# A change to a kernel

A Trainium2 kernel in raw Bass. Each change is traced through the code before it is run; then its result is given, and at the end why.

## The inputs

From the reference program:

~~~python
D_MODEL = 1024
BATCH = 1
SEQ = 1024
DEPTH = 1
DEC_BATCH = 8
DEC_SEQ = 8
PAST_LEN = 8192
PAGE_SIZE = 128
D_MIX = D_MODEL
W_A = D_MIX // 2
W_B = D_MIX - W_A
H_A = 8
H_B = 8
HD_B = W_B // H_B
D_IN = 2 * W_A + 2 * W_B
D_FF = 4 * D_MODEL
CONV_A_WIDTH = 31
CONV_B_WIDTH = 4
RG_C = 8.0
EPS = 1e-6
kernel_name = "hymba_conformer_rglru_adaln_decoder_step"
_drawn_inputs = setup_inputs
def setup_inputs(seed: int = 0) -> dict:
    key = jax.random.key(seed)
    ks = jax.random.split(key, 40)
    f32 = jnp.float32
    def nrm(k, shape, scale):
        return jax.random.normal(k, shape, f32) * scale
    u = jax.random.uniform(ks[0], (DEPTH, W_B), f32, 0.9, 0.999)
    a_base = u ** (1.0 / RG_C)
    lru_lambda = jnp.log(a_base) - jnp.log1p(-a_base)
    return {
        "x_prompt": nrm(ks[1], (BATCH, SEQ, D_MODEL), 1.0),
        "x_sample": nrm(ks[2], (DEC_BATCH, DEC_SEQ, D_MODEL), 1.0),
        "c_prompt": nrm(ks[3], (BATCH, D_MODEL), 1.0),
        "c_sample": nrm(ks[4], (DEC_BATCH, D_MODEL), 1.0),
        "state_conv_a": nrm(ks[5], (DEPTH, DEC_BATCH, CONV_A_WIDTH - 1, W_A), 1.0),
        "state_conv_b": nrm(ks[6], (DEPTH, DEC_BATCH, CONV_B_WIDTH - 1, W_B), 1.0),
        "state_lru_h": nrm(ks[7], (DEPTH, DEC_BATCH, W_B), 0.5),
        "w_ada": nrm(ks[8], (DEPTH, D_MODEL, 6 * D_MODEL), D_MODEL ** -0.5),
        "b_ada": nrm(ks[9], (DEPTH, 6 * D_MODEL), 0.02),
        "g_mix": 1.0 + nrm(ks[10], (DEPTH, D_MODEL), 0.02),
        "w_in": nrm(ks[11], (DEPTH, D_MODEL, D_IN), D_MODEL ** -0.5),
        "b_in": nrm(ks[12], (DEPTH, D_IN), 0.02),
        "conv_a_w": nrm(ks[13], (DEPTH, CONV_A_WIDTH, W_A), CONV_A_WIDTH ** -0.5),
        "conv_a_b": nrm(ks[14], (DEPTH, W_A), 0.02),
        "ln_a_g": 1.0 + nrm(ks[15], (DEPTH, W_A), 0.02),
        "ln_a_b": nrm(ks[16], (DEPTH, W_A), 0.02),
        "conv_b_w": nrm(ks[17], (DEPTH, CONV_B_WIDTH, W_B), CONV_B_WIDTH ** -0.5),
        "conv_b_b": nrm(ks[18], (DEPTH, W_B), 0.02),
        "w_gate_a": nrm(ks[19], (DEPTH, H_B, HD_B, HD_B), HD_B ** -0.5),
        "b_gate_a": nrm(ks[20], (DEPTH, W_B), 0.02),
        "w_gate_x": nrm(ks[21], (DEPTH, H_B, HD_B, HD_B), HD_B ** -0.5),
        "b_gate_x": nrm(ks[22], (DEPTH, W_B), 0.02),
        "lru_lambda": lru_lambda,
        "w_out": nrm(ks[23], (DEPTH, D_MIX, D_MODEL), D_MIX ** -0.5),
        "g_ffn": 1.0 + nrm(ks[24], (DEPTH, D_MODEL), 0.02),
        "w_up": nrm(ks[25], (DEPTH, D_MODEL, D_FF), D_MODEL ** -0.5),
        "w_down": nrm(ks[26], (DEPTH, D_FF, D_MODEL), D_FF ** -0.5),
        "g_final": 1.0 + nrm(ks[27], (D_MODEL,), 0.02),
    }
def setup_inputs(seed=0):
    import zlib
    import numpy as np
    out = dict(_drawn_inputs(seed))
    spreads = {}
    factors = {'g_mix': 2.956,
     'conv_a_b': 8.0,
     'ln_a_g': 22.406,
     'ln_a_b': 23.601,
     'b_gate_a': 8.0,
     'b_gate_x': 8.0,
     'g_ffn': 3.649,
     'g_final': 9.787}
    for name, (base, spread) in spreads.items():
        noise = np.random.default_rng([zlib.crc32(name.encode()), seed]).standard_normal(out[name].shape)
        drawn = base * np.exp(spread * noise) if base else spread * noise
        out[name] = __import__('jax').numpy.asarray(drawn.astype(out[name].dtype))
    for name, factor in factors.items():
        out[name] = (out[name] * factor).astype(out[name].dtype)
    return out
~~~

## The kernel

This version passes the check below. Parts that the changes do not touch are left out, as marked.

~~~python
from contextlib import ExitStack
import concourse.bass as bass
from concourse import mybir
F32 = mybir.dt.float32
F32R = mybir.dt.float32r
ALU = mybir.AluOpType
ACT = mybir.ActivationFunctionType
AX = mybir.AxisListType
P = 128
D = 1024
KD = D // P
SEQ = 1024
NB, TB = 8, 8
SMP = NB * TB
TOK = SEQ + SMP
NT = SEQ // P + 1
WA = 512
J = WA // P
KA, KB = 31, 4
# ... lines 20 to 23 left out
NC = 3
CW = [CH, CH, TOK - 2 * CH]
PROMPT2 = SEQ - 2 * CH
HALF = SEQ // 2
GA_P = KA - 1 + SEQ
GA_S = KA - 1 + TB
GA_W = GA_P + NB * GA_S
RB_P = KB - 1 + SEQ
RB_S = KB - 1 + TB
RB_W = RB_P + NB * RB_S
STEPS_A = KA + 1
# ... lines 35 to 38 left out
N_PAR = C_CBW + KB * J
# ... lines 40 to 49 left out
W_OUT0 = 16
W_MLP0 = W_OUT0 + KD
def trunk(nc, x_prompt, x_sample, c_prompt, c_sample, state_conv_a, state_conv_b, state_lru_h,
# ... lines 53 to 56 left out
    with ctx:
# ... lines 58 to 75 left out
        caw = sb("caw", [P, KA * J])
# ... lines 77 to 91 left out
        raw = sb("raw", [P, 2, D])
        tail_b = sb("tail_b", [P, J, NB * (KB - 1)])
        tail_bp = sb("tail_bp", [P, J, KB - 1])
        rr = shared([("tail_a", [P, J, NB * (KA - 1)], F32)],
# ... lines 96 to 101 left out
        rx = shared([("conv_a_below", [P, J, TOK], F32), ("smp_prod", [P, 2, SMP, KA], F32)],
                    [("conv_a", [P, J, TOK], F32), ("gel", [P, J, TOK], F32)],
                    [("x2", [P, NT, D], F32)])
        conv_a, smp_prod, gel, x2 = rx["conv_a"], rx["smp_prod"], rx["gel"], rx["x2"]
        rh = shared([("ada0", [P, ADA0, KD, GW], F32)],
                    [("tmp_a", [P, KD, TOK], F32), ("tmp_b", [P, KD, TOK], F32)],
                    [("act_hi", [P, KD, TOK], F32R), ("act_lo", [P, KD, TOK], F32R)])
        ada0, act_hi, act_lo = rh["ada0"], rh["act_hi"], rh["act_lo"]
        tmp_a, tmp_b = rh["tmp_a"], rh["tmp_b"]
        rw = shared([("ld_sa", [120, 2, WA], F32), ("ld_c", [9, 2, D], F32),
                     ("ld_par", [P, 3, P], F32), ("ld_sb", [NB * (KB - 1), WA], F32)],
                    [("lru", [P, J, TOK], F32), ("ga", [P, J, GA_W], F32), ("rec", [P, J, RB_W], F32),
                     ("sg", [P, TOK], F32), ("ada_rows", [P, GW], F32),
                     ("tail_p", [P, J, KA - 1], F32)],
                    [("above_h", [P, J, TOK], F32), ("ada_h", [P, J, GA_W], F32R), ("ada_l", [P, J, RB_W], F32R)],
                    [("aw_hi", [P, 2, D], F32R), ("aw_lo", [P, 2, D], F32R)],
                    [("wb_hi", [P, KD, D], F32R), ("wb_lo", [P, KD, D], F32R)])
        ld_sa, ld_c, ld_par, ld_sb = (rw[n] for n in ("ld_sa", "ld_c", "ld_par", "ld_sb"))
        lru, ga, rec, sg, wb_hi, wb_lo = (rw[n] for n in ("lru", "ga", "rec", "sg", "wb_hi", "wb_lo"))
        tail_p = rw["tail_p"]
        cb = ga[:, :, 0:TOK]
        ada_rows, aw_hi, aw_lo = rw["ada_rows"], rw["aw_hi"], rw["aw_lo"]
        ada_h, ada_l = rw["ada_h"][:, :, KA - 1:KA - 1 + D], rw["ada_l"][:, :, KB - 1:KB - 1 + D]
        rg = shared([("gt_p", [P, D], F32), ("gt_s", [SMP, D], F32)],
                    [("wg", [P, 2, J, P], F32), ("rstd", [P, TOK], F32)])
        wg, rstd, gt_p, gt_s = rg["wg"], rg["rstd"], rg["gt_p"], rg["gt_s"]
# ... lines 128 to 143 left out
        act_ord, dve_ord = sem("act_ord"), sem("dve_ord")
# ... lines 145 to 156 left out
        hi_ready, lo_ready = sem("hi_ready"), sem("lo_ready")
        strip_a, strip_b = sem("strip_a"), sem("strip_b")
        evac_a, evac_b = sem("evac_a"), sem("evac_b")
        ga_ready, conva_tap, convb_tap = sem("ga_ready"), sem("conva_tap"), sem("convb_tap")
        smp_ready, smp_sum, smp_bias = sem("smp_ready"), sem("smp_sum"), sem("smp_bias")
        gated, tails = sem("gated"), sem("tails")
        st_tr, st_cp = sem("st_tr"), sem("st_cp")
        gate_a, gate_x = sem("gate_a"), sem("gate_x")
        a_done, th_done, q_done, m_done, h_done, yb_done = (
            sem(n) for n in ("a_done", "th_done", "q_done", "m_done", "h_done", "yb_done"))
        k_done = sem("k_done")
        mean_done, xc_done, sq_done, var_done, sd_done, xs_done, sig_done, ya_done = (
            sem(n) for n in ("mean_done", "xc_done", "sq_done", "var_done", "sd_done", "xs_done",
                             "sig_done", "ya_done"))
        yhi_done, ylo_done = sem("yhi_done"), sem("ylo_done")
        yah_done, yal_done, a2_done, hend_done = (sem(n) for n in ("yah_done", "yal_done", "a2_done", "hend_done"))
# ... lines 173 to 177 left out
        ga_s = ga[:, :, GA_P:GA_W].rearrange("p j (b s) -> p j b s", s=GA_S)
        caw_j = caw[:, :].rearrange("p (k j) -> p j k", j=J)
        prod_v = smp_prod[:, :, :, :].rearrange("p s (b t) k -> p s b t k", t=TB)
# ... lines 181 to 185 left out
        raw_k = raw[:, :, :].rearrange("p s (k n) -> p s k n", n=P)
# ... lines 187 to 189 left out
        a_t = [tmp_b[:, J + j, :] for j in range(J)]
        m_t = [tmp_a[:, J + j, :] for j in range(J)]
        g_t = [tmp_b[:, j, :] for j in range(J)]
        a2 = rstd
        gx_t = [tmp_a[:, j, :] for j in range(J)]
        xsq = lru
        LO_SLOT = (2, 3, 4, 7, 5, 6, 0, 1)
        def wait(eng, s, value):
            if not isinstance(value, int) or value > 0:
                eng.wait_ge(s, value)
# ... lines 200 to 215 left out
        def _(sp):
# ... lines 217 to 219 left out
            def load_piece(n_ge, slot, src, view):
                wait(sp, lo_ready, n_ge)
                dst = raw_k[:, slot, :, :] if view else raw[:, slot, :]
                sp.dma_start(dst, src).then_inc(raw_in[slot], 16)
            def load_ada(m, i):
                wait(sp, ada_lo, 4 * m + i - 1)
# ... lines 226 to 250 left out
            def load_late(a, i):
                wait(sp, late_used, 4 * (a - 1) + (0, 2, 1, 3)[i] + 1)
                at = (ADA0 + ADA_S + a) * GW + i * P
                sp.dma_start(ada_late[:, i, :, :], wada_v[:, :, at:at + P]).then_inc(late_in[i], 16)
            def load_out(k):
                load_piece(W_OUT0 + k - 1, k % 2, w_out[0, k * P:(k + 1) * P, :], False)
# ... lines 257 to 277 left out
            half_rows = 4 * (KA - 1)
            sp.wait_ge(st_cp, 5)
            sp.dma_start(ca_prompt[0, 0], stage[0:KA - 1, 2, :]).then_inc(staged_out, 16)
# ... lines 281 to 283 left out
            sp.dma_start(cb_prompt[0, 0], stage[64:64 + KB - 1, 2, :]).then_inc(staged_out, 16)
            sp.dma_start(cb_sample[0].rearrange("b s c -> (b s) c"),
                         stage[32:32 + NB * (KB - 1), 2, :]).then_inc(staged_out, 16)
# ... lines 287 to 312 left out
            sp.wait_ge(hi_ready, W_MLP0 + 8 * NBLK)
            sp.wait_ge(lo_ready, W_MLP0 + 8 * NBLK)
            sp.dma_start(raw[:, 0, :], g_final.partition_broadcast(P)).then_inc(gf_in, 16)
# ... lines 316 to 321 left out
        def _(pool):
# ... lines 323 to 328 left out
            pool.memset(ga[:, :, 0:KA - 1], 0.0).then_inc(ga_ready, 1)
            pool.memset(rec[:, :, 0:KB - 1], 0.0).then_inc(pool_set, 1)
            pool.memset(wg[:, :, :, :], 0.0).then_inc(pool_set, 1)
            def lo(n, slot, dst, hi):
                pool.wait_ge(hi_ready, n + 1)
                pool.tensor_tensor(dst, raw[:, slot, :], hi.bitcast(F32), ALU.subtract).then_inc(lo_ready, 1)
            def strip_lo(n, slot, used, count):
                wait(pool, used, count)
                lo(n, slot, w_lo[:, slot, :], w_hi[:, slot, :])
            def split_ada(q, slot):
                pool.wait_ge(ada_hi, q + 1)
                pool.tensor_tensor(aw_lo[:, slot, :], raw_ada[:, slot, :],
                                   aw_hi[:, slot, :].bitcast(F32), ALU.subtract).then_inc(ada_lo, 1)
            strip_lo(0, 0, strip_a, 0)
            strip_lo(1, 1, strip_b, 0)
            for p in range(KD):
                pool.wait_ge(mh_a, p + 1)
                k, cols, _ = unit(2 * p + 1)
                pool.tensor_tensor(act_lo[:, k, cols], xu[:, (2 * p + 1) % 4, :], act_hi[:, k, cols].bitcast(F32),
                                   ALU.subtract).then_inc(nlo_odd, 1)
            def product(j):
                pool.wait_ge(evac_b, NC * (j + 1))
                pool.wait_ge(evac_a, NC * (j + 1))
                pool.tensor_tensor(ga[:, j, KA - 1:GA_P], ga[:, j, KA - 1:GA_P], sg[:, 0:SEQ],
                                   ALU.mult).then_inc(ga_ready, 1)
                pool.tensor_tensor(ga_s[:, j, :, KA - 1:GA_S], ga_s[:, j, :, KA - 1:GA_S],
                                   sg[:, SEQ:TOK].rearrange("p (b t) -> p b t", t=TB),
                                   ALU.mult).then_inc(ga_ready, 1)
            def sample_taps(j, slot):
                pool.wait_ge(ga_ready, 2 * j + 3)
                wait(pool, smp_sum, j - 1)
                for t in range(TB):
                    last = pool.tensor_tensor(prod_v[:, slot, :, t, :], ga_s[:, j, :, t:t + KA],
                                              caw_j[:, bass.ds(j, 1), :].broadcast_to([P, NB, KA]), ALU.mult)
                last.then_inc(smp_ready, 1)
            def step(m):
                if m < 2 * J - 1:
                    strip_lo(2 * m + 2, 0, strip_a, NC * (m + 1))
                if 0 < m <= ADA_S:
                    split_ada(4 * m - 2, 0)
                    split_ada(4 * m - 1, 1)
                if m < 2 * J - 1:
                    strip_lo(2 * m + 3, 1, strip_b, NC * (m + 1))
                if m < ADA_S:
                    split_ada(4 * m, 0)
                if 0 < m < J:
                    product(m)
                if m < ADA_S:
# ... lines 377 to 382 stand in the diff
            sample_taps(0, 0)
            for m in range(1, J + 1):
                step(m)
            pool.wait_ge(ga_ready, 2 * J + 1)
            for j in range(J):
                pool.tensor_copy(tail_a[:, j, :].rearrange("p (b s) -> p b s", b=NB), ga_s[:, j, :, TB:GA_S])
            pool.tensor_copy(tail_p[:, :, :], ga[:, :, SEQ:GA_P]).then_inc(tails, 1)
            for m in range(J + 1, 2 * J - 1):
                step(m)
            pool.wait_ge(evac_a, (J + 2) * NC)
            pool.wait_ge(evac_b, (J + 2) * NC)
            for j in range(J):
                pool.tensor_copy(tail_b[:, j, :].rearrange("p (b s) -> p b s", b=NB), rec_s[:, j, :, TB:RB_S])
            pool.tensor_copy(tail_bp[:, :, :], rec[:, :, SEQ:RB_P]).then_inc(tails, 1)
            pool.wait_ge(tails, 2)
            def sample_gate(g, row0):
                for k in range(KD):
# ... lines 400 to 429 stand in the diff
                pool.tensor_copy(h_end[:, j, 1:9],
                                 m_t[j][:, SEQ:TOK].rearrange("p (b t) -> p b t", t=TB)[:, :, TB - 1]).then_inc(hend_done, 1)
            pool.wait_ge(late_mod, 1)
            sample_gate(1, M_GTF)
            pool.wait_ge(lo_ready, W_OUT0 + KD)
            lo(W_MLP0, 0, w_lo[:, 0, :], w_hi[:, 0, :])
            lo(W_MLP0 + 1, 1, w_lo[:, 1, :], w_hi[:, 1, :])
            def mlp(b, last):
                n = W_MLP0 + 2 + 8 * b
                pool.wait_ge(tile_done, NT * (b + 1))
                lo(n, 0, wb_lo[:, 0, :], wb_hi[:, 0, :])
                lo(n + 1, 1, wb_lo[:, 1, :], wb_hi[:, 1, :])
                strip_lo(n + 2, 0, up_done, 12 * b + 3)
                lo(n + 3, 1, wb_lo[:, 2, :], wb_hi[:, 2, :])
                lo(n + 4, 0, wb_lo[:, 3, :], wb_hi[:, 3, :])
                strip_lo(n + 5, 1, up_done, 12 * b + 6)
# ... lines 446 to 452 left out
        def _(act):
            ordered = [0]
            def own(ins):
                ordered[0] += 1
                ins.then_inc(act_ord, 1)
                act.wait_ge(act_ord, ordered[0])
# ... lines 459 to 471 left out
            load_rows(ld_par[0:KA * J, 1, :], conv_a_w[0].rearrange("k (j p) -> (k j) p", p=P), par_in)
# ... lines 473 to 480 left out
            def norm(n, t, src, junk, wait_free):
                wait_free()
                r = rows[t]
                own(act.activation(junk[0:r, 0:D], src[0:r, t, :], ACT.Square, accum_out=ssq[0:r, 0, t:t + 1]))
                act.activation(ssq[0:r, 1, t:t + 1], ssq[0:r, 0, t:t + 1], ACT.Sqrt, scale=1.0 / D,
                               bias=eps[0:r, :]).then_inc(std_done, 1)
            def modulate(n, t, scale, shift0, slot, lo_sem, free):
                hf = xn[:, slot, :].rearrange("p (k c) -> p k c", c=P)
                if t < NT - 1:
                    act.wait_ge(tr_done, n + 1)
                    wait(act, lo_sem, free)
# ... lines 492 to 499 left out
            def hi(n, slot, dst, loaded):
                act.wait_ge(raw_in[slot], loaded)
                act.activation(dst, raw[:, slot, :], ACT.Copy).then_inc(hi_ready, 1)
            def strip_hi(n, slot, used, count):
                wait(act, used, count)
# ... lines 505 to 513 left out
            def ada_split(m, i):
                q, slot = 4 * m + i, i % 2
                wait_apart(act, ada_in[slot], 16 * (2 * m + i // 2 + 1))
                wait(act, ada_used, q - 1)
# ... lines 518 to 522 left out
            def ada0_high(e):
                g, i = ADA_PLAIN + e // 4, e % 4
                act.wait_ge(ada0_in[g][i // 2], 16)
                wait(act, ada0_free, e - 3)
                act.activation(ada_h[:, e % 4, :], ada0[:, g, 2 * i:2 * i + 2, :].rearrange("p a b -> p (a b)"),
                               ACT.Copy).then_inc(ada0_hi, 1)
            def norm_x(t):
                norm(t, t, x2, sg, lambda: act.wait_ge(x_in[t], 16))
# ... lines 531 to 537 left out
            own(act.activation(sp[:, 0, :], par[:, C_LAM:C_LAM + J], ACT.Abs))
# ... lines 539 to 563 left out
            def unit_full(u):
                k, cols, bank = unit(u)
                act.wait_ge(xt_done, u + 1)
                wait(act, nlo_even, u // 2 - 1)
# ... lines 568 to 583 left out
            act.activation(act_hi[:, :, SEQ:TOK], xs, ACT.Copy).then_inc(mh_a, 1)
            def chunk_out(c, src_bank, dst_p, dst_s, func, bias, done):
                if c < 2:
                    act.activation(dst_p(c * CH, CH), ps[:, src_bank, 0:CH], func, bias=bias).then_inc(done, 1)
                else:
                    act.activation(dst_p(c * CH, PROMPT2), ps[:, src_bank, 0:PROMPT2], func, bias=bias)
                    act.activation(dst_s, ps[:, src_bank, PROMPT2:PROMPT2 + SMP].rearrange("p (b t) -> p b t", t=TB),
                                   func, bias=bias).then_inc(done, 1)
            def value_out(c, bank, j):
                chunk_out(c, bank, lambda o, w: ga[:, j, KA - 1 + o:KA - 1 + o + w], ga_s[:, j, :, KA - 1:GA_S],
                          ACT.Identity, par[:, bass.ds(C_BIN + j, 1)], evac_a)
            def gate_out(c, bank, j):
                chunk_out(c, bank, lambda o, w: sg[:, o:o + w], sg[:, SEQ:TOK].rearrange("p (b t) -> p b t", t=TB),
                          ACT.Sigmoid, par[:, bass.ds(C_BIN + J + j, 1)], evac_b)
            def rec_out(c, bank, j, done):
                chunk_out(c, bank, lambda o, w: rec[:, j, KB - 1 + o:KB - 1 + o + w], rec_s[:, j, :, KB - 1:RB_S],
                          ACT.Identity, par[:, bass.ds(C_BIN + 2 * J + j, 1)], done)
            def gelu_out(c, bank, j, done):
                chunk_out(c, bank, lambda o, w: gel[:, j, o:o + w],
                          gel[:, j, SEQ:TOK].rearrange("p (b t) -> p b t", t=TB), ACT.Gelu_apprx_tanh,
                          par[:, bass.ds(C_BIN + 3 * J + j, 1)], done)
            def step(m, out_a, out_b):
# ... lines 606 to 614 left out
                if m < 2 * J - 1:
                    act.wait_ge(raw_in[0], 16 * (m + 2))
                    act.activation(w_hi[:, 0, :], raw[:, 0, :], ACT.Copy).then_inc(hi_ready, 1)
# ... lines 618 to 623 left out
                if m < 2 * J - 1:
                    act.wait_ge(raw_in[1], 16 * (m + 2))
                    act.activation(w_hi[:, 1, :], raw[:, 1, :], ACT.Copy).then_inc(hi_ready, 1)
# ... lines 627 to 629 left out
            def glu_step(j):
                def out_b(c, bank):
                    if c == 0:
                        act.wait_ge(ga_ready, 2 * j + 1)
# ... lines 634 to 640 left out
            act.wait_ge(ga_ready, 1)
# ... lines 642 to 645 left out
            for s in range(2):
                act.wait_ge(raw_in[s], 32)
                act.activation(w_hi[:, s, :], raw[:, s, :], ACT.Copy).then_inc(hi_ready, 1)
            ada_split(0, 0)
            ada_split(0, 1)
            def rec_step(q):
                step(q + J, lambda c, bank: rec_out(c, bank, 2 * q, evac_a),
                     lambda c, bank: rec_out(c, bank, 2 * q + 1, evac_b))
            def deviation(c):
                t0, w = c * CH, CW[c]
                act.wait_ge(var_done, c + 1)
                act.activation(rstd[:, t0:t0 + w], ps[:, 5 + c, 0:w], ACT.Sqrt, bias=eps[:, :]).then_inc(sd_done, 1)
            def w_out_hi(k):
                hi(W_OUT0 + k, k % 2, wb_hi[:, k, :], 16 * ((W_OUT0 + k) // 2 + 1))
            def gelu_step(q, last):
                def out_a(c, bank):
                    if q == 0 and c == 0:
                        act.wait_ge(smp_sum, J)
                        for j in range(J):
                            out_s = conv_a[:, j, SEQ:TOK]
                            act.activation(out_s, out_s, ACT.Identity,
# ... lines 667 to 676 stand in the diff
            for j in range(1, J):
                glu_step(j)
            for q in range(J // 2):
                rec_step(q)
            gelu_step(0, False)
            gelu_step(1, True)
            act.wait_ge(k_done, 3 + 8)
            def gate_act(dst, bank, ready, j, g, done):
                act.wait_ge(ready, NC * j + 2)
                act.activation(dst[:, 0:2 * CH].rearrange("p (a b) -> p a b", b=CH), ps[:, bank:bank + 2, 0:CH], ACT.Tanh,
                               scale=0.5, bias=hb[:, g, j:j + 1]).then_inc(done, 2)
                act.wait_ge(ready, NC * j + 3)
                act.activation(dst[:, 2 * CH:TOK], ps[:, bank + 2, 0:CW[2]], ACT.Tanh,
                               scale=0.5, bias=hb[:, g, j:j + 1]).then_inc(done, 1)
            def recurrence(j):
                gate_act(m_t[j], 0, gate_a, j, 0, evac_a)
                act.wait_ge(evac_a, NC * (2 * J + j + 1))
                act.activation(a_t[j], m_t[j], ACT.Exp, scale=k4[:, 1, j:j + 1], bias=k4[:, 1, j:j + 1]).then_inc(a_done, 1)
                act.wait_ge(a_done, j + 1)
                act.activation(m_t[j], m_t[j], ACT.Tanh, scale=k4[:, 0, j:j + 1], bias=k4[:, 0, j:j + 1]).then_inc(th_done, 1)
                gate_act(gx_t[j], 3, gate_x, j, 1, evac_b)
# ... lines 698 to 701 left out
            act.wait_ge(q_done, 1)
            w_out_hi(4)
            recurrence(2)
            act.wait_ge(q_done, 2)
            w_out_hi(5)
            recurrence(3)
            def span(h):
                return slice(0, HALF) if h == 0 else slice(HALF, TOK)
            def roots(h):
                for j in range(J):
                    act.wait_ge(q_done, j + 1)
                    act.activation(m_t[j][:, span(h)], m_t[j][:, span(h)], ACT.Sqrt).then_inc(m_done, 1)
            def yb_hi(h, j):
# ... lines 715 to 719 left out
                if h == 1:
                    ins = act.activation(stk[:, J + j, 0:SMP], gel[:, j, SEQ:TOK], ACT.Copy)
                ins.then_inc(yhi_done, 1)
            def ya(h):
                act.wait_ge(xs_done, NC)
# ... lines 725 to 732 left out
                if h == 1:
                    ins = act.activation(stk[:, 0:J, 0:SMP], conv_a[:, :, SEQ:TOK], ACT.Copy)
# ... lines 735 to 743 left out
            def gates_out(first, bank_p, bank_s):
# ... lines 745 to 747 left out
                act.wait_ge(xs_done, NC)
# ... lines 749 to 752 left out
            act.wait_ge(st_tr, 6)
# ... lines 754 to 759 left out
            for t in range(NT):
# ... lines 761 to 767 left out
                def free():
                    act.wait_ge(rmw_done, t + 1)
                    wait(act, tr_done, t)
                norm(n, t, x2, xn[:, 0, :], free)
            modulate(NT - 1, NT - 1, sc_f, M_SHF, 1, nlo_done, 0)
            def mlp(b, last):
                n = W_MLP0 + 2 + 8 * b
                half = W_MLP0 // 2 + 1 + 4 * b
                def down(i, at, slot):
                    hi(n, slot, wb_hi[:, i, :], 16 * (half + at // 2 + 1))
                def strip(at, slot, count):
                    wait(act, up_done, count)
                    hi(n, slot, w_hi[:, slot, :], 16 * (half + at // 2 + 1))
                def relu_sq(i):
                    for c in range(NC):
# ... lines 783 to 785 left out
                        wait(act, r2_done, 12 * b + q - 1)
                        act.activation(r, ps[:, up_bank(i, c), 0:CW[c]], ACT.Relu).then_inc(up_evac, 1)
                        act.wait_ge(up_evac, 12 * b + q + 1)
                        if c < 2:
                            act.activation(wb_hi[:, FI + i, c * CH:(c + 1) * CH], r, ACT.Square).then_inc(ffhi_done, 1)
                        else:
                            act.activation(wb_hi[:, FI + i, c * CH:SEQ], r[:, 0:PROMPT2], ACT.Square)
# ... lines 793 to 814 left out
            for t in range(NT):
                r = rows[t]
                act.wait_ge(rmw_done, NT * (NBLK + 1) - NT + t + 1)
                own(act.activation(xn[0:r, 0, :], x2[0:r, t, :], ACT.Square, accum_out=ssq[0:r, 0, t:t + 1]))
# ... lines 819 to 821 left out
        def _(dve):
            ordered = [0]
            def own(ins):
                ordered[0] += 1
                ins.then_inc(dve_ord, 1)
                dve.wait_ge(dve_ord, ordered[0])
# ... lines 828 to 836 left out
            dve.tensor_copy(caw[:, :], ps[:, 1, P:P + KA * J]).then_inc(par_cp, 1)
            dve.tensor_copy(h0[:, :, :], ps[:, 1, 256:288].rearrange("p (b j) -> p b j", j=J)).then_inc(par_cp, 1)
            dve.tensor_copy(rec_s[:, :, :, 0:KB - 1],
                            ps[:, 1, 288:384].rearrange("p (j b s) -> p j b s", j=J, s=KB - 1)).then_inc(par_cp, 1)
            dve.wait_ge(c_cp, 1)
            dve.wait_ge(c_silu, 1)
            dve.tensor_tensor(stk[:, :, C_LO:C_LO + 9], c_t[:, :, :],
                              stk[:, :, 0:9].bitcast(F32), ALU.subtract).then_inc(c_cp, 1)
# ... lines 845 to 848 left out
            def scale_rows(n, t, src, dst):
                r = rows[t]
                dve.wait_ge(std_done, n + 1)
                own(dve.reciprocal(ssq[0:r, 2, t:t + 1], ssq[0:r, 1, t:t + 1]))
                dve.tensor_scalar(dst, src[0:r, t, :], ssq[0:r, 2, t:t + 1], None, ALU.mult).then_inc(xn_done, 1)
            def modulate(n, t, scale, shift0, slot, free, lo_sem):
                hf = xn[:, slot, :].rearrange("p (k c) -> p k c", c=P)
                dve.wait_ge(tr_done, n + 1)
                wait(dve, nhi_done, free)
# ... lines 858 to 864 left out
                else:
                    hs = hf[:, :, 0:SMP].rearrange("p k (b t) -> p k b t", t=TB)
                    src = ps[:, b:b + 2, :].rearrange("p a (k c) -> p (a k) c", c=P)[:, :, 0:SMP].rearrange(
                        "p k (b t) -> p k b t", t=TB)
                    for k in range(KD):
                        last = dve.tensor_tensor(hs[:, k], src[:, k],
                                                 scale[:, k, 1:9].unsqueeze(2).broadcast_to([P, NB, TB]), ALU.mult)
                    own(last)
                    for k in range(KD):
                        last = dve.tensor_tensor(hs[:, k], hs[:, k],
                                                 mod[:, shift0 + k, 1:9].unsqueeze(2).broadcast_to([P, NB, TB]), ALU.add)
# ... lines 876 to 878 left out
                dve.tensor_tensor(act_lo[:, :, cols], hf[:, :, 0:rows[t]], act_hi[:, :, cols].bitcast(F32),
                                  ALU.subtract).then_inc(lo_sem, 1)
            def ada0_low(e):
                g, i = ADA_PLAIN + e // 4, e % 4
                dve.wait_ge(ada0_hi, e + 1)
                dve.tensor_tensor(ada_l[:, e % 4, :], ada0[:, g, 2 * i:2 * i + 2, :].rearrange("p a b -> p (a b)"),
                                  ada_h[:, e % 4, :].bitcast(F32), ALU.subtract).then_inc(ada0_lo, 1)
# ... lines 886 to 894 left out
            own(dve.tensor_scalar(w_, u_, -1.0, None, ALU.add))
            own(dve.tensor_tensor(e_, e_, w_, ALU.subtract))
            own(dve.reciprocal(w_, u_))
            own(dve.tensor_tensor(e_, e_, w_, ALU.mult))
            own(dve.tensor_tensor(ln_, ln_, e_, ALU.add))
            own(dve.tensor_scalar(w_, par[:, C_LAM:C_LAM + J], -1.0, 0.0, ALU.mult, ALU.max))
            own(dve.tensor_tensor(ln_, ln_, w_, ALU.add))
# ... lines 902 to 907 left out
            for h in range(2):
                dve.wait_ge(sa_tr, h + 1)
                dve.tensor_copy(ga_s[:, :, 4 * h:4 * h + 4, 0:KA - 1],
                                ps[:, 2 + h, 0:480].rearrange("p (j b s) -> p j b s", j=J, s=KA - 1)).then_inc(sa_cp, 1)
# ... lines 912 to 920 left out
            def unit_full(u):
                k, cols, bank = unit(u)
                dve.wait_ge(xt_done, u + 1)
                wait(dve, nlo_odd, u // 2 - 1)
# ... lines 925 to 928 left out
            for p in range(KD):
# ... lines 930 to 937 left out
                dve.tensor_tensor(act_lo[:, k, cols], xu[:, 2 * p % 4, :], act_hi[:, k, cols].bitcast(F32),
                                  ALU.subtract).then_inc(nlo_even, 1)
# ... lines 940 to 944 left out
            for k in range(KD):
                last = dve.tensor_tensor(xs[:, k].rearrange("p (b t) -> p b t", t=TB), src[:, k].rearrange("p (b t) -> p b t", t=TB),
                                         sc_m[:, k, 1:9].unsqueeze(2).broadcast_to([P, NB, TB]), ALU.mult)
            own(last)
            for k in range(KD):
                last = dve.tensor_tensor(xs[:, k].rearrange("p (b t) -> p b t", t=TB), xs[:, k].rearrange("p (b t) -> p b t", t=TB),
                                         mod[:, M_SHM + k, 1:9].unsqueeze(2).broadcast_to([P, NB, TB]), ALU.add)
            last.then_inc(mf_d, 1)
            dve.wait_ge(mh_a, KD + 1)
            dve.tensor_tensor(act_lo[:, :, SEQ:TOK], xs, act_hi[:, :, SEQ:TOK].bitcast(F32),
                              ALU.subtract).then_inc(nlo_even, 1)
            def conv(src, src_s, width, taps, out, j, done, bias_col, base):
                out_s = out[:, j, SEQ:TOK].rearrange("p (b t) -> p b t", t=TB)
                for k in range(width):
                    w = taps(k)
                    win, win_s = src[:, j, k:k + SEQ], src_s[:, j, :, k:k + TB]
                    if k == 0:
                        bias = par[:, bass.ds(bias_col + j, 1)]
                        dve.tensor_scalar(out[:, j, 0:SEQ], win, w, bias, ALU.mult, ALU.add).then_inc(done, 1)
                        dve.tensor_scalar(out_s, win_s, w, bias, ALU.mult, ALU.add).then_inc(done, 1)
                    else:
                        dve.wait_ge(done, 2 * width * j + 2 * k - 1 + base)
                        dve.scalar_tensor_tensor(out=out[:, j, 0:SEQ], in0=win, scalar=w, in1=out[:, j, 0:SEQ],
# ... lines 968 to 972 left out
            def conv_a_tile(j):
                out, out_s, bias = conv_a[:, j, 0:SEQ], conv_a[:, j, SEQ:TOK], par[:, bass.ds(C_CAB + j, 1)]
                for k in range(KA):
                    w, win, a = caw[:, bass.ds(j + k * J, 1)], ga[:, j, k:k + SEQ], acc[k % 2]
                    if k == 0:
                        dve.tensor_scalar(a, win, w, bias, ALU.mult, ALU.add).then_inc(conva_tap, 1)
                    elif k == 1:
                        dve.tensor_scalar(a, win, w, None, ALU.mult).then_inc(conva_tap, 1)
                    else:
                        if k == KA // 2:
                            dve.wait_ge(smp_ready, j + 1)
                            dve.tensor_reduce(out_s, smp_prod[:, j % 2, :, :], AX.X, ALU.add).then_inc(smp_sum, 1)
                        dve.wait_ge(conva_tap, STEPS_A * j + k - 1)
                        dve.scalar_tensor_tensor(out=out if k == KA - 1 else a, in0=win, scalar=w, in1=a,
                                                 op0=ALU.mult, op1=ALU.add).then_inc(conva_tap, 1)
                dve.wait_ge(conva_tap, STEPS_A * j + KA)
# ... lines 989 to 999 stand in the diff
            dve.wait_ge(tails, 1)
            def over_tiles(ap, w):
                return ap.unsqueeze(1).broadcast_to([P, J, w])
            def centre(c):
                t0, w = c * CH, CW[c]
                dve.wait_ge(mean_done, c + 1)
                dve.tensor_tensor(conv_a[:, :, t0:t0 + w], conv_a[:, :, t0:t0 + w], over_tiles(ps[:, 2 + c, 0:w], w),
                                  ALU.subtract).then_inc(xc_done, 1)
            def square(c):
                t0, w = c * CH, CW[c]
                dve.wait_ge(xc_done, c + 1)
                dve.wait_ge(ada_used, 4 * ADA_S)
                dve.tensor_tensor(xsq[:, :, t0:t0 + w], conv_a[:, :, t0:t0 + w], conv_a[:, :, t0:t0 + w],
                                  ALU.mult).then_inc(sq_done, 1)
            for j in range(J):
                dve.wait_ge((evac_a, evac_b)[j % 2], NC * (J + 1 + j // 2))
                conv(rec, rec_s, KB, lambda k: par[:, C_CBW + j + k * J:C_CBW + j + k * J + 1], cb, j, convb_tap, C_CBB, 0)
                if j == 1:
                    for c in range(NC):
                        centre(c)
                    for c in range(NC):
                        square(c)
            def normalise(c):
                t0, w = c * CH, CW[c]
                dve.wait_ge(sd_done, c + 1)
                own(dve.reciprocal(rstd[:, t0:t0 + w], rstd[:, t0:t0 + w]))
                dve.tensor_tensor(conv_a[:, :, t0:t0 + w], conv_a[:, :, t0:t0 + w], over_tiles(rstd[:, t0:t0 + w], w),
                                  ALU.mult).then_inc(xs_done, 1)
            def gated_input(j):
# ... lines 1029 to 1035 stand in the diff
            half_rows = 4 * (KA - 1)
# ... lines 1037 to 1057 stand in the diff
                if h == 0:
                    own(dve.memset(m_t[j][:, 0:1], 1.0))
                else:
                    own(dve.tensor_tensor(h0_a[:, :], firsts(a_t[j]), h0[:, :, j], ALU.mult))
                    own(dve.memset(firsts(a_t[j]), 0.0))
                own(dve.scalar_tensor_tensor(out=g_t[j][:, at], in0=m_t[j][:, at], scalar=0.5, in1=g_t[j][:, at],
                                             op0=ALU.mult, op1=ALU.mult))
                if h == 1:
                    dve.scalar_tensor_tensor(out=g_t[j][:, HALF:HALF + 1], in0=a_t[j][:, HALF:HALF + 1],
                                             scalar=h_mid[:, j:j + 1], in1=g_t[j][:, HALF:HALF + 1],
                                             op0=ALU.mult, op1=ALU.add)
                    own(dve.tensor_tensor(firsts(g_t[j]), firsts(g_t[j]), h0_a[:, :], ALU.add))
                dve.tensor_tensor_scan(m_t[j][:, at], a_t[j][:, at], g_t[j][:, at], 0.0, ALU.mult,
                                       ALU.add).then_inc(h_done, 1)
                dve.wait_ge(h_done, J * h + j + 1)
                if h == 0:
                    dve.tensor_copy(h_mid[:, j:j + 1], m_t[j][:, HALF - 1:HALF])
                dve.tensor_tensor(gel[:, j, at], m_t[j][:, at], gel[:, j, at], ALU.mult).then_inc(yb_done, 1)
            def ya_lo(h):
                at = slice(h * HALF, (h + 1) * HALF)
                dve.wait_ge(yah_done, h + 1)
                ins = dve.tensor_tensor(act_lo[:, 0:J, at], conv_a[:, :, at], act_hi[:, 0:J, at].bitcast(F32), ALU.subtract)
                if h == 1:
                    ins = dve.tensor_tensor(stk[:, 0:J, SMP:P], conv_a[:, :, SEQ:TOK],
                                            stk[:, 0:J, 0:SMP].bitcast(F32), ALU.subtract)
                ins.then_inc(yal_done, 1)
            def yb_lo(h, j):
                at = slice(h * HALF, (h + 1) * HALF)
                dve.wait_ge(yhi_done, J * h + j + 1)
                ins = dve.tensor_tensor(act_lo[:, J + j, at], gel[:, j, at], act_hi[:, J + j, at].bitcast(F32),
                                        ALU.subtract)
                if h == 1:
                    ins = dve.tensor_tensor(stk[:, J + j, SMP:P], gel[:, j, SEQ:TOK], stk[:, J + j, 0:SMP].bitcast(F32),
                                            ALU.subtract)
# ... lines 1092 to 1097 stand in the diff
            for j in range(J):
                recur(1, j)
            ya_lo(1)
            for j in range(J):
                yb_lo(1, j)
            dve.wait_ge(late_used, 4 * LATE)
            b_late = par[:, C_BADA + ROW_L:C_BADA + 48].unsqueeze(2).broadcast_to([P, 48 - ROW_L, 9])
            dve.tensor_tensor(mod[:, ROW_L:48, :], ps[:, 7, 0:9 * (48 - ROW_L)].rearrange("p (r c) -> p r c", c=9),
                              b_late, ALU.add).then_inc(late_mod, 1)
            dve.wait_ge(ada_evac, ADA0 + ADA_S)
            dve.wait_ge(late_mod, 1)
            scales(sc_f, M_SCF, C_GFFN)
            def add_tile(t, bank, first):
                src = ps[:, bank:bank + 2, :].rearrange("p a b -> p (a b)")
                if t < NT - 1:
                    dve.tensor_tensor(src, src, gt_p[:, :], ALU.mult).then_inc(gated, 1)
# ... lines 1114 to 1125 left out
            for t in range(NT):
# ... lines 1127 to 1132 left out
                wait(dve, tr_done, t)
                scale_rows(n, t, x2, xn[0:rows[t], 0, :])
            modulate(NT - 1, NT - 1, sc_f, M_SHF, 1, NT - 1, nlo_done)
            def squares(b):
                for q in range(12):
# ... lines 1138 to 1145 left out
                    ins = dve.tensor_tensor(wb_lo[:, FI + i, cols], f[:, 0:n], wb_hi[:, FI + i, cols].bitcast(F32),
                                            ALU.subtract)
                    if c == 2:
                        ins = dve.tensor_tensor(stk[:, i, SMP:P], f[:, PROMPT2:CW[c]], stk[:, i, 0:SMP].bitcast(F32),
                                                ALU.subtract)
# ... lines 1151 to 1164 left out
            def final(t):
                r = rows[t]
                dve.wait_ge(std_done, 2 * NT + t + 1)
                own(dve.reciprocal(ssq[0:r, 2, t:t + 1], ssq[0:r, 1, t:t + 1]))
                dve.scalar_tensor_tensor(out=x2[0:r, t, :], in0=x2[0:r, t, :], scalar=ssq[0:r, 2, t:t + 1],
                                         in1=raw[0:r, 0, :], op0=ALU.mult, op1=ALU.mult).then_inc(fin_y, 1)
# ... lines 1171 to 1175 left out
        def _(pe):
# ... lines 1177 to 1247 left out
            nc.tensor.transpose(ps[:, 1, P:P + KA * J], ld_par[0:KA * J, 1, :], ident[0:KA * J, 0:KA * J])
# ... lines 1249 to 1294 left out
            def var_a(c):
                pe.wait_ge(sq_done, c + 1)
                if c == 1:
                    pe.wait_ge(ada_evac, ADA0 + ADA_S)
                if c == 0:
                    pe.wait_ge(conva_tap, STEPS_A * J)
                mean(c, 5 + c, lambda j: xsq[:, j, c * CH:c * CH + CW[c]], var_done)
            def step(m, last=False):
                for s, done in ((0, strip_a), (1, strip_b)):
                    pe.wait_ge(hi_ready, 2 * m + s + 1)
                    pe.wait_ge(lo_ready, 2 * m + s + 1)
                    for c in range(NC):
                        out, count = ((evac_b, NC * m - 1), (evac_b, NC * m), (evac_a, NC * m + 1),
                                      (evac_a, NC * m + 2), (evac_a, NC * m + 3), (evac_b, NC * m + 1))[3 * s + c]
                        wait(pe, out, count)
                        strip(s, (s + c) % 2, c, done)
                        if isinstance(m, int) and s == 0 and c == 0 and 2 <= m <= ADA_S + 1:
                            group_turn(ADA0 + m - 2, 7, 0)
                        if isinstance(m, int) and c > 0 and m <= ADA_S:
# ... lines 1314 to 1321 stand in the diff
                ada(i, 6, aw_hi[:, i % 2, :], aw_lo[:, i % 2, :], ada_used)
            def first_step():
                for u in range(4, 14):
                    turn_unit(u)
                for c in range(NC):
                    pe.wait_ge(nlo_even, (4, 8, 9)[c])
                    pe.wait_ge(nlo_odd, (4, 8, 8)[c])
                    for s, done in ((0, strip_a), (1, strip_b)):
                        if c == 0:
                            pe.wait_ge(hi_ready, s + 1)
                            pe.wait_ge(lo_ready, s + 1)
                        strip(s, 2 * c + s, c, done)
                        if c == 0 and s == 0:
                            turn_unit(14)
                            turn_unit(15)
                            turn_samples()
                pe.wait_ge(evac_a, NC)
# ... lines 1339 to 1347 left out
            def turn_state(n, bank, r, src):
                wait(pe, st_cp, n)
                for j in range(J):
                    last = nc.tensor.transpose(ps[0:r, bank, j * P:(j + 1) * P], src(j), ident[:, :])
                last.then_inc(st_tr, 1)
            def recurrent_gates(j):
                pe.wait_ge(convb_tap, 2 * KB * (j + 1))
                for g, done, out in ((0, gate_a, evac_a), (1, gate_x, evac_b)):
# ... lines 1356 to 1370 left out
            pe.wait_ge(evac_a, 2 * J * NC)
            pe.wait_ge(evac_b, 2 * J * NC)
            recurrent_gates(0)
            pe.wait_ge(tails, 1)
            pe.wait_ge(sd_done, NC)
            turn_state(0, 6, KA - 1, lambda j: tail_p[:, j, :])
            recurrent_gates(1)
            late_piece(0)
            turn_state(1, 6, 4 * (KA - 1), lambda j: tail_a[:, j, 0:120])
            recurrent_gates(2)
            late_piece(1)
            turn_state(2, 6, 4 * (KA - 1), lambda j: tail_a[:, j, 120:240])
            recurrent_gates(3)
            pe.wait_ge(tails, 2)
            turn_state(3, 6, KB - 1, lambda j: tail_bp[:, j, :])
            late_piece(2)
            turn_state(4, 6, NB * (KB - 1), lambda j: tail_b[:, j, :])
# ... lines 1388 to 1400 left out
            pe.wait_ge(evac_a, 3 * J * NC)
            pe.wait_ge(evac_b, 3 * J * NC)
            pe.wait_ge(st_cp, 5)
            pe.wait_ge(tails, 3)
            gates(M_GTM, 4, 2)
            def tile_product(t, bank, n_k, act_k, ready, slots, middle=None):
                for k in range(n_k):
# ... lines 1408 to 1410 left out
                    halves = [(ps[:, bank + h, :], wb_hi[:, k, h * 512:(h + 1) * 512],
                               wb_lo[:, slots[k], h * 512:(h + 1) * 512]) for h in range(2)]
# ... lines 1413 to 1425 left out
            def w_out_ready(k):
                pe.wait_ge(hi_ready, W_OUT0 + k + 1)
                pe.wait_ge(lo_ready, W_OUT0 + k + 1)
            for t in range(NT):
# ... lines 1430 to 1439 left out
                tile_product(t, out_bank(t), KD,
                             lambda k: (act_hi[:, k, t * P:(t + 1) * P], act_lo[:, k, t * P:(t + 1) * P]),
                             w_out_ready if t == 0 else lambda k: None, LO_SLOT,
                             (lambda: turn(2, 2, xn[:, 0, :])) if t == 4 else None)
                if t == 1:
# ... lines 1445 to 1447 left out
                    last.then_inc(st_tr, 1)
# ... lines 1449 to 1456 left out
            def mlp(b, first):
                n = W_MLP0 + 8 * b
                for i in range(FI):
                    at = (0, 1, 4, 7)[i]
                    pe.wait_ge(hi_ready, n + at + 1)
                    pe.wait_ge(lo_ready, n + at + 1)
                    if i == 1:
                        pe.wait_ge(rmw_done, NT * b + NT - 1)
                    for c in range(NC):
# ... lines 1466 to 1472 left out
                        wait(pe, up_evac, 12 * b + 3 * i + c - 5)
                        strip(i % 2, up_bank(i, c), c, up_done)
                if first:
                    pe.wait_ge(up_evac, 12)
                    pe.wait_ge(tails, 4)
                    gates(M_GTF, 6, 4)
                    pe.wait_ge(gt_cp, 4)
                for t in range(NT):
# ... lines 1481 to 1483 left out
                    def ready(k):
                        if t == 0:
                            pe.wait_ge(hi_ready, n + (3, 4, 6, 7)[k])
                            pe.wait_ge(lo_ready, n + (3, 4, 6, 7)[k])
# ... lines 1488 to 1490 left out
                    tile_product(t, 6 if t % 2 == 0 else 4, FI,
                                 lambda k: (wb_hi[:, FI + k, t * P:(t + 1) * P], wb_lo[:, FI + k, t * P:(t + 1) * P]),
# ... lines 1493 to 1502 left out
_OUTS = [(1, SEQ, D), (NB, TB, D), (1, 1, KA - 1, WA), (1, 1, KB - 1, WA), (1, 1, WA),
         (1, NB, KA - 1, WA), (1, NB, KB - 1, WA), (1, NB, WA)]
# ... lines 1505 to 1519 left out
~~~

## The check

Each version is built for the chip and then run in the instruction-level simulator with its race detector on. The run must end, and the outputs must be finite and agree with the reference within bounds. A version can fail by a data race, a semaphore race, a deadlock, NaN or inf, wrong values, a read of memory that it has not written, or a refusal by the build. The simulator fills memory that was never written with NaN and refuses most reads of bytes that still belong to an earlier tile.

## Change 1, to the kernel above

~~~diff
--- before.py
+++ after.py
@@ -377,6 +377,7 @@
                     split_ada(4 * m + 1, 1)
                 if 0 < m < J:
                     sample_taps(m, m % 2)
+            product(0)
             step(0)
             pool.wait_ge(sa_cp, 2)
             pool.wait_ge(xt_done, 2 * KD + 1)
@@ -400,30 +401,12 @@
                     last = pool.tensor_copy(gt_tok[:, g, k, :].rearrange("p (b t) -> p b t", t=TB),
                                             mod[:, row0 + k, 1:9].unsqueeze(2).broadcast_to([P, NB, TB]))
                 last.then_inc(tails, 1)
-            def w_out_lo(k):
-                pool.wait_ge(lo_ready, W_OUT0 + k)
-                lo(W_OUT0 + k, k % 2, wb_lo[:, LO_SLOT[k], :], wb_hi[:, k, :])
-            pool.wait_ge(convb_tap, 2 * KB * J)
-            pool.wait_ge(var_done, NC)
-            w_out_lo(0)
-            w_out_lo(1)
-            pool.wait_ge(xs_done, NC)
-            for j in range(J):
-                if j == 1:
-                    pool.wait_ge(st_tr, 1)
-                w_out_lo(j + 2)
-                pool.wait_ge(a_done, j + 1)
-                wait(pool, q_done, j)
-                pool.tensor_tensor(a2[:, :], a_t[j], a_t[j], ALU.mult).then_inc(a2_done, 1)
             pool.wait_ge(st_tr, 3)
             pool.wait_ge(ada_tr, ADA0 + ADA_S)
             pool.wait_ge(ada_evac, ADA0 + ADA_S)
             sample_gate(0, M_GTM)
             pool.wait_ge(evac_a, 2 * J * NC)
             pool.wait_ge(evac_b, 2 * J * NC)
-            pool.wait_ge(q_done, J)
-            w_out_lo(6)
-            w_out_lo(7)
             for j in range(J):
                 pool.wait_ge(h_done, J + j + 1)
                 pool.tensor_copy(h_end[:, j, 0:1], m_t[j][:, SEQ - 1:SEQ])
@@ -667,10 +650,11 @@
                                            bias=par[:, C_CAB + j:C_CAB + j + 1]).then_inc(smp_bias, 1)
                     gelu_out(c, bank, 2 * q, evac_a)
                 def out_b(c, bank):
-                    gelu_out(c, bank, 2 * q + 1, evac_b)
                     if last and c == 0:
                         for n in range(NC):
                             deviation(n)
+                    gelu_out(c, bank, 2 * q + 1, evac_b)
+                    if last and c == 0:
                         w_out_hi(0)
                         w_out_hi(1)
                 step(q + J + J // 2, out_a, out_b)
@@ -989,11 +973,6 @@
                 dve.tensor_tensor(out, out, acc[1], ALU.add).then_inc(conva_tap, 1)
                 dve.wait_ge(conva_tap, STEPS_A * (j + 1))
             dve.wait_ge(sa_cp, 2)
-            dve.wait_ge(evac_a, NC)
-            dve.wait_ge(evac_b, NC)
-            dve.tensor_tensor(ga[:, 0, KA - 1:GA_P], ga[:, 0, KA - 1:GA_P], sg[:, 0:SEQ], ALU.mult).then_inc(ga_ready, 1)
-            dve.tensor_tensor(ga_s[:, 0, :, KA - 1:GA_S], ga_s[:, 0, :, KA - 1:GA_S],
-                              sg[:, SEQ:TOK].rearrange("p (b t) -> p b t", t=TB), ALU.mult).then_inc(ga_ready, 1)
             with dve.Fori(0, J) as j:
                 dve.wait_ge(ga_ready, 2 * j + 3)
                 conv_a_tile(j)
@@ -1029,7 +1008,9 @@
                 dve.wait_ge(evac_b, NC * (2 * J + j + 1))
                 dve.scalar_tensor_tensor(out=g_t[j], in0=gx_t[j], scalar=1.0, in1=cb[:, j, :], op0=ALU.add,
                                          op1=ALU.mult)
-                dve.wait_ge(a2_done, j + 1)
+                dve.wait_ge(a_done, j + 1)
+                wait(dve, q_done, j)
+                own(dve.tensor_tensor(a2[:, :], a_t[j], a_t[j], ALU.mult))
                 dve.wait_ge(th_done, j + 1)
                 dve.scalar_tensor_tensor(out=m_t[j], in0=a2[:, :], scalar=1.0, in1=m_t[j], op0=ALU.add,
                                          op1=ALU.mult).then_inc(q_done, 1)
@@ -1037,21 +1018,35 @@
             def staged(n, dst, r):
                 dve.wait_ge(st_tr, n + 1)
                 dve.tensor_copy(dst, ps[0:r, 6, :]).then_inc(st_cp, 1)
-            for c in range(NC):
-                normalise(c)
+            def w_out_lo(k):
+                dve.wait_ge(lo_ready, W_OUT0 + k)
+                dve.wait_ge(hi_ready, W_OUT0 + k + 1)
+                dve.tensor_tensor(wb_lo[:, LO_SLOT[k], :], raw[:, k % 2, :], wb_hi[:, k, :].bitcast(F32),
+                                  ALU.subtract).then_inc(lo_ready, 1)
+            normalise(0)
+            dve.wait_ge(convb_tap, 2 * KB * J)
+            dve.wait_ge(tails, 2)
+            w_out_lo(0)
+            normalise(1)
+            w_out_lo(1)
+            normalise(2)
+            dve.wait_ge(xs_done, NC)
             staged(0, stage[0:KA - 1, 2, :], KA - 1)
+            w_out_lo(2)
             gated_input(0)
             staged(1, stage[0:half_rows, 0, :], half_rows)
+            w_out_lo(3)
             gated_input(1)
             staged(2, stage[0:half_rows, 1, :], half_rows)
+            w_out_lo(4)
             gated_input(2)
             staged(3, stage[64:64 + KB - 1, 2, :], KB - 1)
+            w_out_lo(5)
             gated_input(3)
             staged(4, stage[32:32 + NB * (KB - 1), 2, :], NB * (KB - 1))
             def firsts(ap):
                 return ap[:, SEQ:TOK].rearrange("p (b t) -> p b t", t=TB)[:, :, 0]
             dve.wait_ge(q_done, J)
-            dve.wait_ge(a2_done, J)
             def recur(h, j):
                 at = slice(0, HALF) if h == 0 else slice(HALF, TOK)
                 dve.wait_ge(m_done, J * h + j + 1)
@@ -1092,6 +1087,8 @@
                 ins.then_inc(ylo_done, 1)
             for j in range(J):
                 recur(0, j)
+                if j in (1, 3):
+                    w_out_lo(6 + j // 2)
             ya_lo(0)
             for j in range(J):
                 yb_lo(0, j)
@@ -1314,8 +1311,8 @@
                             ada_piece(m - 1, 2 * s + c - 1)
                         if isinstance(m, int) and m == 2 * J - 2 and s == 1:
                             mean_a(c)
-                        if last and 1 <= 3 * s + c <= NC:
-                            var_a(3 * s + c - 1)
+                        for n in ((), (0,), (1, 2))[c] if last and s == 0 else ():
+                            var_a(n)
             def ada_piece(m, i):
                 pe.wait_ge(ada_hi, 4 * m + i + 1)
                 pe.wait_ge(ada_lo, 4 * m + i + 1)
~~~

### Trace

1. The diff, in order.
 a. Pool: `product(0)` is inserted before `step(0)`. It touches `ga`, `ga_s`, `sg`, `evac_a`, `evac_b`, `ga_ready`.
 b. Pool loses `w_out_lo(0..7)`, the four `a2` products, and waits on `convb_tap`, `var_done`, `xs_done`, `st_tr` 1, `a_done`, `q_done`.
 c. ACT: the three `deviation(n)` calls go before `gelu_out` in the last step. They touch `rstd`, banks 5 to 7, `sd_done`.
 d. DVE loses the tile 0 product and its two evac waits.
 e. DVE: `gated_input` computes `a2` itself.
 f. DVE: `w_out_lo` is woven among `normalise`, `staged` and `gated_input`; `a2_done` goes.
 g. DVE: `w_out_lo(6)` follows `recur(0, 1)`, `w_out_lo(7)` follows `recur(0, 3)`.
 h. PE: `var_a(0)` after s=0, c=1; `var_a(1)`, `var_a(2)` after s=0, c=2.

2. Product 0, counts. The Pool memset gives `ga_ready` 1 and the two products give 2 and 3. The DVE waits `2 * j + 3` = 3 at j=0, `sample_taps(0, 0)` waits 3, and ACT's `glu_step(1)` waits `2 * j + 1` = 3 before rewriting `sg`. For j=1 Pool brings 5, which matches. All increments now come from one engine.

3. Product 0, deadlock? It waits `evac_a` and `evac_b` >= 3. Those need the first strips, which need `hi_ready` and `lo_ready` 1 and 2 and `nlo_odd`; `strip_lo(0..1)` and the `nlo_odd` loop precede on Pool. The DVE's `nlo_even` 9 comes before its conv loop. ACT's `ga_ready` 1 is the memset. The next Pool wait was `strip_a` 3 anyway. Closed by that order.

4. Product 0, memory. It writes `ga_s[..., KA-1:]`, while the DVE's state copy writes `0:KA-1`, so they are disjoint; the taps, which read both, come after `pool.wait_ge(sa_cp, 2)`. The removed DVE waits are carried by `ga_ready` 3, since Pool saw both evacs first. All operands are SBUF, legal for GpSimd, which per the Trainium skill cannot touch PSUM.

5. Does moving the deviations block PE and ACT? They need `var_done` 3 before `evac_b` moves for c=0. Previously `var_a(2)` came after strip s=1, c=0. Now the tuple gives () at c=0, (0,) at c=1, (1, 2) at c=2, only for s=0. All three are issued before the strip that starts `out_b`. With m=7, strip s=1, c=2 waits `evac_b` 22, which is after the deviations, and their sources precede it.

6. What does `var_a(2)` need? `sq_done` 3. The DVE squares at j=1, after `evac_b` 15 (step 4) and `mean_done` 3 (step 6). Neither depends on step 7. Banks 5+c: `var_a(0)` waits for all of `conva_tap`, and `var_a(1)` waits `ada_evac` before banks 6 and 7, with `var_a(2)` behind it on PE. The later gates wait `evac_b` 24, after the deviations on ACT. No new bank overlap.

7. `a2` on the DVE. `a2 = rstd`. The old reader is `normalise(2)`; `dve.wait_ge(xs_done, NC)` precedes `gated_input(0)`. Each later write waits `q_done` j, which is the previous read of `a2`. The read follows `own(...)`, so the same-engine read-after-write has its semaphore, which the Trainium skill's VectorE page requires. `a_done` j+1 covers `a_t`. No printed line still waits on `a2_done`.

8. Layout for `w_out_lo`, in floats per partition, taking the shared lists in sequence and `GW` = 512 from `2 * GW = D`. `lru` 0–4352, `ga` 4352–9784, `rec` 9784–14244, `sg` 14248–15336, `ada_rows` to 15848, `tail_p` to 15968. `wb_lo` slot s starts at 8192 + 1024s.

9. Who last uses each slot?
 k=0,1,2 take slots 2,3,4, all `rec`: its readers are the conv (`convb_tap` 32 = 8 per tile by 4) and the Pool tail copies (`tails` 2); both are awaited.
 k=3, slot 7: `ada_rows` and `tail_p`. It follows `staged(0)`, which waits `st_tr` 1; the PE transpose reading `tail_p` is done, and the group transposes come earlier on PE, whose matmuls complete in order.
 k=4,5, slots 5,6: `rec`, `sg`, `ada_rows`. The Pool products reading `sg` precede `tails` 2.
 k=6,7, slots 0,1: the end of `ga` tile 3, thus `cb` 3, and `rec`. `gated_input(3)` read `cb` 3, and its evac wait follows the PE gates that read it.

10. `lo_ready` now has two incrementing engines. Pool brings it to 16 (pieces 0 to 15). The DVE waits `W_OUT0 + k` before each of its own, so it starts at 16 and ends at 24. Pool resumes only after `pool.wait_ge(lo_ready, W_OUT0 + KD)` = 24. No two engines' increments can compete for one threshold. `hi_ready` >= 17+k orders `wb_hi` and, through ACT's `raw_in` wait, `raw`.

11. Cycles through the new DVE order. `load_out(2)` waits `lo_ready` 17, met by `w_out_lo(0)`; that needs `w_out_hi(0)`, which follows only the deviations and one gelu. `w_out_lo(2)` precedes `gated_input(0)`; in the old code it also preceded it, through Pool's `a2`. `w_out_hi(4)` waits `q_done` 1 and the DVE asks for it after `gated_input(1)`; `w_out_hi(5)` waits `q_done` 2 and is asked for after `gated_input(2)`. Both are met. The calls for pieces 2 and 3 on ACT are left out.

12. A tighter edge: `w_out_lo(4)` now follows `staged(2)`, which needs `st_tr` 3 and so `late_piece(1)`. If SP queued `load_out(6)` (waiting `lo_ready` 21) before the loads for that piece, there would be a ring. SP's queue order is left out. Open, with no evidence for it.

13. `w_out_lo(6)` needs `hi_ready` 23 between `recur(0, 1)` and `recur(0, 2)`. ACT's call of `w_out_hi(6)` is left out. If it stood after `yb_hi(0, 2)` there would be a ring; anywhere up to `yb_hi(0, 1)` is fine. Likewise `w_out_hi(7)` may follow `yb_hi(0, 3)`, since `yb_done` 4 precedes it. The placing is unprinted, so this is a residual risk only.

14. The Pool block's removed waits. `sample_gate(0)` still waits `tails` 2, `st_tr` 3 and the ada counts. `st_tr` 3 means PE saw `st_cp` 2, so the DVE is past `staged(1)` and all of `normalise`; `tail_a` is transposed. What else `gt_tok` may share is left out. The `h_end` copies still wait `h_done`, which follows `q_done` 4.

15. Weighing. No certain fault appears in the printed lines. The riskiest new access is `w_out_lo` over old `rec`, `sg` and `cb` bytes from another engine, closed by `dve.wait_ge(tails, 2)` with the `convb_tap` wait, and for `cb` by `gated_input(3)`. What remains is a possible ring through unprinted ACT or SP order (steps 12 and 13). The forecast is a pass.

Verdict before the run: it passes the check (chance of passing: 80 in 100).

### Result

The version passed the check.

## Why change 1 passed

A near version failed with a data race:

~~~text
RaceCondition: Single-core race (core 0)
WRITE(rstd) without proper synchronization with prior op READ(rstd) which is DVE instruction #273, but this WRITE is only synchronized with DVE instructions through #272.
Prior Instruction I-2503 : DVE TensorScalarPtr wait:S[th_done]>=1 out=[dt.float32@tmp_a_set+4352:[[8704, 128], [1, 1088]]] in=[dt.float32@rstd_set:[[1088, 128], [1, 1088]], 1, dt.float32@tmp_a_set+4352:[[8704, 128], [1, 1088]]] op0=AluOpType.add reverse0=False op1=AluOpType.mult reverse1=False apply_transpose=False is_tensor_scalar_addr=False is_scalar_tensor_tensor=True is_tensor_tensor_scan=False negate_second_output=False  update:S[q_done]++1
[cut]
~~~

From that version to this one:

~~~diff
--- before.py
+++ after.py
@@ -1010,4 +1010,5 @@
                                          op1=ALU.mult)
                 dve.wait_ge(a_done, j + 1)
+                wait(dve, q_done, j)
                 own(dve.tensor_tensor(a2[:, :], a_t[j], a_t[j], ALU.mult))
                 dve.wait_ge(th_done, j + 1)
~~~

The easiest place to break was the `a2` product that moved from Pool to the DVE. `a2 = rstd` is one buffer reused for every tile j. `gated_input(j)` reads it in the `scalar_tensor_tensor` that carries `.then_inc(q_done, 1)`, and `gated_input(j + 1)` overwrites it. Both now run on the DVE, where issue order alone is not accepted as ordering.

The line that keeps it right is `wait(dve, q_done, j)` before `own(dve.tensor_tensor(a2[:, :], a_t[j], a_t[j], ALU.mult))`. At j=0 it is empty, since `wait` skips 0, and `dve.wait_ge(xs_done, NC)` covers `normalise`. From j=1 it waits for the previous read.

The near version lacked only that line. Its message names the pair's earlier half: DVE #273, the read of `rstd_set` with `wait:S[th_done]>=1` and `update:S[q_done]++1`, which is tile 0's read. The later WRITE was synchronized only through #272; likely it is tile 1's `a2` product.

The rule, from the message: a same-engine overwrite on the DVE needs a wait or an explicit drain that covers the earlier reader's completion. The VectorE skill page documents the read-after-write form, which `own` serves; it does not measure this write-after-read. In the kernel before the change, Pool's `wait(pool, q_done, j)` gave the protection.

On a chip. No chip run of this version is shown, and a pass in the simulator leaves that open.

The trace in hindsight. Step 7 decided it: each later write "waits `q_done` j, which is the previous read of `a2`".

Step 13 holds where it says "`yb_done` 4 precedes it" for `w_out_hi(7)` after `yb_hi(0, 3)`: `w_out_lo(7)` follows `recur(0, 3)`, which brings `yb_done` to 4. Step 9 is false where it gives slots 0 and 1 as "the end of `ga` tile 3" and `rec`: in step 8's layout tile 3 is 8426–9784, so slot 0, which starts at 8192, also takes the end of `ga` tile 2, and the two slots take all of tile 3. That part of tile 2 lies in its sample columns, outside `cb`, and its Pool readers precede `tails` 2, so the step's conclusion stands.

The pass settles the rings left open in steps 12 and 13 for the simulator. Both rested on left-out lines: SP's load order and ACT's placing of `w_out_hi(6)` and `w_out_hi(7)`. Step 8's layout took `GW` = 512 from the `2 * GW = D` view, and step 11 left the ACT calls for pieces 2 and 3 unseen. Step 14 left what `gt_tok` may share unseen.

To carry over. When a product into a reused scratch buffer moves onto the engine that also reads it, check that each overwrite still follows a wait or an explicit drain that covers the previous read's completion; here the old cross-engine wait moved with it.
